# A change to a kernel

A Trainium2 kernel in Tile for eight cores. Each change is traced through the code before it is run; then its result is given, and at the end why.

## The inputs

From the reference program:

~~~python
D_MODEL = 1024
BATCH = 1
SEQ = 1024
DEPTH = 1
GRID_W = 64
CTX_LEN = 256
HEAD_DIM = 64
N_Q_HEADS = 12
N_KV_HEADS = 4
Q_PER_KV = N_Q_HEADS // N_KV_HEADS
ATTN_WIDTH = N_Q_HEADS * HEAD_DIM
KV_WIDTH = N_KV_HEADS * HEAD_DIM
N_FOURIER_GROUPS = 4
FOURIER_GROUP_DIM = 64
FOURIER_WIDTH = N_FOURIER_GROUPS * FOURIER_GROUP_DIM
MIX_WIDTH = FOURIER_WIDTH + ATTN_WIDTH
IN_WIDTH = FOURIER_WIDTH + ATTN_WIDTH + 2 * KV_WIDTH
Q_BLOCK = 128
ROPE_BASE = 10000.0
N_EXPERTS = 16
EC_CAPACITY_FACTOR = 2
D_EXPERT = 2048
N_MOD = 6
NORM_EPS = 1e-6
kernel_name = "hymba_fnet_gqa_ec_moe_dit"
_drawn_inputs = setup_float32
def setup_float32(seed: int = 0) -> dict:
    key = jax.random.key(0)
    ks = jax.random.split(key, 20)
    f32 = jnp.float32
    nrm = lambda k, shp, s: jax.random.normal(k, shp, f32) * s
    return {
        "x": nrm(ks[0], (BATCH, SEQ, D_MODEL), 1.0),
        "c": nrm(ks[1], (BATCH, D_MODEL), 1.0),
        "ctx": nrm(ks[2], (BATCH, CTX_LEN, D_MODEL), 1.0),
        "c_ctx": nrm(ks[3], (D_MODEL,), 1.0),
        "w_mod": nrm(ks[4], (DEPTH, D_MODEL, N_MOD * D_MODEL), 0.5 * D_MODEL ** -0.5),
        "b_mod": nrm(ks[5], (DEPTH, N_MOD * D_MODEL), 0.02),
        "norm_mix_g": 1.0 + nrm(ks[6], (DEPTH, D_MODEL), 0.1),
        "norm_ffn_g": 1.0 + nrm(ks[7], (DEPTH, D_MODEL), 0.1),
        "w_in": nrm(ks[8], (DEPTH, D_MODEL, IN_WIDTH), D_MODEL ** -0.5),
        "w_four": nrm(ks[9], (DEPTH, N_FOURIER_GROUPS, FOURIER_GROUP_DIM, FOURIER_GROUP_DIM), FOURIER_GROUP_DIM ** -0.5),
        "q_norm_g": 1.0 + nrm(ks[10], (DEPTH, HEAD_DIM), 0.1),
        "k_norm_g": 1.0 + nrm(ks[11], (DEPTH, HEAD_DIM), 0.1),
        "w_out": nrm(ks[12], (DEPTH, MIX_WIDTH, D_MODEL), MIX_WIDTH ** -0.5),
        "w_router": nrm(ks[13], (DEPTH, D_MODEL, N_EXPERTS), D_MODEL ** -0.5),
        "w_gate": nrm(ks[14], (DEPTH, N_EXPERTS, D_MODEL, D_EXPERT), D_MODEL ** -0.5),
        "w_up": nrm(ks[15], (DEPTH, N_EXPERTS, D_MODEL, D_EXPERT), D_MODEL ** -0.5),
        "w_down": nrm(ks[16], (DEPTH, N_EXPERTS, D_EXPERT, D_MODEL), D_EXPERT ** -0.5),
        "final_norm_g": 1.0 + nrm(ks[17], (D_MODEL,), 0.1),
    }
def setup_float32(seed=0):
    import zlib
    import numpy as np
    out = dict(_drawn_inputs(seed))
    spreads = {}
    factors = {'ctx': 8.0,
     'c_ctx': 3.504,
     'b_mod': 4.156,
     'norm_mix_g': 4.409,
     'norm_ffn_g': 3.05,
     'q_norm_g': 8.0,
     'k_norm_g': 8.0}
    for name, (base, spread) in spreads.items():
        noise = np.random.default_rng([zlib.crc32(name.encode()), seed]).standard_normal(out[name].shape)
        drawn = base * np.exp(spread * noise) if base else spread * noise
        out[name] = __import__('jax').numpy.asarray(drawn.astype(out[name].dtype))
    for name, factor in factors.items():
        out[name] = (out[name] * factor).astype(out[name].dtype)
    return out
def setup_inputs():
    return {k: jnp.asarray(v).astype(jnp.bfloat16) for k, v in setup_float32(0).items()}
~~~

## The kernel

This version passes the check below. Parts that the changes do not touch are left out, as marked.

~~~python
import numpy as np
import concourse.bass as bass
import concourse.tile as tile
from concourse import mybir
F32, F16, BF, I32 = mybir.dt.float32, mybir.dt.float16, mybir.dt.bfloat16, mybir.dt.int32
ALU = mybir.AluOpType
ACT = mybir.ActivationFunctionType
AX = mybir.AxisListType.X
GROUPS = [list(range(8))]
EPS = 1e-6
ALLAX = ("core_a", "core_b", "hbm")
def input_shard_spec():
    return {
        "c": (None, ALLAX),
        "c_ctx": (ALLAX,),
        "w_mod": (None, ALLAX, None),
        "w_four": (None, ("core_a", "core_b"), None, None),
        "w_gate": (None, ALLAX, None, None),
        "w_up": (None, ALLAX, None, None),
        "w_down": (None, ALLAX, None, None),
    }
def _rope_tables():
# ... lines 23 to 26 left out
    for ax, pos in ((0, t // 64), (1, t % 64)):
        ang = pos[:, None] * fr[None]
        o = 32 * ax
        c[:, o:o + 16] = np.cos(ang)
# ... lines 31 to 34 left out
def _bcast_dram(ap_row, n):
    return ap_row.partition_broadcast(n)
def kernel(tc, ins, outs):
    nc = tc.nc
    out = outs[0]
    V, S, P, T, SP = nc.vector, nc.scalar, nc.gpsimd, nc.tensor, nc.sync
    ident = np.eye(128)
    k = np.arange(128)
    m_, n_ = np.arange(1024)[:, None], np.arange(512)[None, :]
    ang = 2 * np.pi * ((m_ * n_) % 1024) / 1024.0
    ctab = np.concatenate([np.cos(ang) / 32, np.sin(ang) / 32], 1).astype(np.float16)
    a64 = 2 * np.pi * ((np.arange(64)[:, None] * np.arange(64)[None]) % 64) / 64.0
    cs64 = np.concatenate([np.cos(a64) / 8, -np.sin(a64) / 8], 1).astype(np.float16)
    sgn = np.stack([np.ones(128), 1.0 - 2.0 * (k & 1)]).astype(np.float32)[:, :, None]
    tok = 512 * (k[None, :, None] // 64) + 64 * np.arange(8)[:, None, None] + k[None, :, None] % 64
    tix = np.concatenate([np.full((8, 128, 16), -1024), np.broadcast_to(1023 - tok, (8, 128, 16))], 2).astype(np.int32)
    d_id32 = nc.inline_tensor(ident.astype(np.float32), name="c_id32")
    d_id16 = nc.inline_tensor(ident.astype(np.float16), name="c_id16")
    d_iota = nc.inline_tensor(np.tile(k[None], (128, 1)).astype(np.float16), name="c_iota")
# ... lines 54 to 65 left out
    with contextlib.ExitStack() as es:
        es.enter_context(with_ms)
        mp = es.enter_context(tc.tile_pool(name="m", bufs=1))
        tp = es.enter_context(tc.tile_pool(name="tmp", bufs=2))
        pp = es.enter_context(tc.tile_pool(name="ps", bufs=1, space=bass.MemoryType.PSUM))
        K = 1024
        def A(name, shape, dt, off):
            return mp.tile(shape, dt, name=name, offset=off)
        def big(nm):
            return pp.tile([128, 1024], F32, name=nm, tag="big", bufs=2)
        def big16(nm, dt):
            return pp.tile([128, 2048], dt, name=nm, tag="big", bufs=2)
        def sm(nm):
            return pp.tile([128, 512], F32, name=nm, tag="sm", bufs=4)
        def sm16(nm, dt):
            return pp.tile([128, 1024], dt, name=nm, tag="sm", bufs=4)
        cur = [160 * K]
        def PA(name, shape, dt):
            sz = int(np.prod(shape[1:])) * (4 if dt in (F32, I32) else 2)
            o = cur[0]
            cur[0] = o + (sz + 31) // 32 * 32
            return A(name, shape, dt, o)
# ... lines 88 to 106 left out
        _sm = [0]
        def SMC(n):
            o = _sm[0]
            _sm[0] += n
            assert _sm[0] <= 256
            return small[:, o:o + n]
# ... lines 113 to 144 left out
        def after(ld, target):
            tc.add_manual_dep(ld.ins, target.ins.name, mybir.DependencyInfo(mybir.DependencyClass.Sync, mybir.DependencyReason.DATA), reason="order")
# ... lines 147 to 152 left out
        c2 = tp.tile([128, 2], BF, name="c2", tag="c2", bufs=1)
        S.dma_start(c2[:, 0:1], ins["c"][0, :].unsqueeze(1))
        S.dma_start(c2[:, 1:2], ins["c_ctx"][:].unsqueeze(1))
        bm24 = tp.tile([24, 128], BF, name="bm24", tag="bm24", bufs=1)
        S.dma_start(bm24[0:16, :], ins["b_mod"][0, 0:2048].rearrange("(b p) -> b p", p=128))
        S.dma_start(bm24[16:24, :], ins["norm_mix_g"][0, :].rearrange("(b p) -> b p", p=128))
        xin = ins["x"][0]
        qkg = tp.tile([128, 2, 64], BF, name="qkg", tag="qkg", bufs=1)
# ... lines 161 to 170 left out
        P.memset(vf[:, :, 128:129], 1.0)
        eps_t = SMC(2)
        V.memset(eps_t[:, 0:1], EPS)
        V.memset(eps_t[:, 1:2], 64 * EPS)
        ss = SMC(10)
        rstd = SMC(10)
        def x_tile(t):
            pt = sm16(f"pxt{t}", BF)
            for kk in range(8):
                T.transpose(pt[:, 128 * kk:128 * kk + 128], x_sb[:, t, 128 * kk:128 * kk + 128], idbf[:])
            if t == 6:
                fst["pxt6"] = pt
                return
            if t == 0:
                fst['pxt0'] = pt
            else:
                V.tensor_copy(xT[:, :, 128 * t:128 * t + 128], pt[:].rearrange("p (k n) -> p k n", k=8))
        fst = {}
        def x_sq(t):
            junk = tp.tile([128, 1024], BF, name=f"junk{t}", tag="junk", bufs=2)
            S.activation(junk[:], x_sb[:, t, :], ACT.Square, accum_out=ss[:, t:t + 1])
        def x_rstd(a, b):
            S.activation(rstd[:, a:b], ss[:, a:b], ACT.Ln, scale=1.0 / 1024, bias=eps_t[:, 0:1])
            S.activation(rstd[:, a:b], rstd[:, a:b], ACT.Exp, scale=-0.5)
        cs = tp.tile([128, 2], F32, name="cs", tag="cs", bufs=1)
        S.activation(cs[:], c2[:], ACT.Exp, scale=-1.0)
        V.tensor_scalar(cs[:], cs[:], 1.0, None, ALU.add)
        V.reciprocal(cs[:], cs[:])
        V.tensor_tensor(cs[:], cs[:], c2[:], ALU.mult)
        c4 = tp.tile([128, 2, 2], F16, name="c4", tag="c4", bufs=1)
# ... lines 201 to 203 left out
        def warm0(n):
            pz = sm(f"pv{len(wz_)}")
            wz_.append(1)
            for _ in range(n):
                T.matmul(pz[:], idbf[:], wmod[:, 0:512], start=True, stop=True)
# ... lines 209 to 212 left out
        part1 = tp.tile([128, 32], F32, name="part1", tag="part1", bufs=1)
        ipart1 = V.tensor_reduce(part1[:].rearrange("p (b c) -> p b c", c=2), pm[:, 0:64].rearrange("p (b h c) -> p b c h", h=2, c=2), axis=AX, op=ALU.add)
        with tc.collective(replica_groups=GROUPS, shared_outs=[mod1[:]], sems=1, stream=f"s1") as cc:
            inc = cc.remote_dma_broadcast_einops(mod1[:], part1[:], remote_sem=cc.sems[0], repeat="R p f -> S p R f")
            cc.wait_inc(cc.sems[0], inc, acquire=[mod1[:]])
        gq = A("gq", [128, 2, 2, 64], F32, 52224)
        V.tensor_copy(gq[:, 0, 0, :], qkg[:, 0, :])
        V.tensor_scalar(gq[:, 1, 0, :], qkg[:, 1, :], 8.0, None, ALU.mult)
        gv = gq[:].rearrange("p k s (a f j) -> p k s a f j", a=2, f=2)
        for kq in range(2):
# ... lines 223 to 237 left out
        cs64t = tp.tile([64, 128], F16, name="cs64t", tag="cs64t", bufs=1)
        w4 = tp.tile([64, 64], BF, name="w4", tag="w4", bufs=1)
        sg = SMC(1)
        bm40 = tp.tile([40, 128], BF, name="bm40", tag="bm40", bufs=1)
        wrb = tp.tile([128, 8, 16], BF, name="wrb", tag="wrb", bufs=1)
# ... lines 243 to 250 left out
        SP.dma_start(gfin[:], _bcast_dram(ins["final_norm_g"][:], 128))
        Wg = [[None] * 4 for _ in range(2)]
        Wu = [[None] * 4 for _ in range(2)]
        Wd = [[None] * 4 for _ in range(2)]
        def load_gu(e, which, q, off):
            src = ins["w_gate" if which == 0 else "w_up"]
            t = A(f"w{which}_{e}_{q}", [128, 8, 512], BF, off)
            i = SP.dma_start(t[:], src[0, e].rearrange("(k p) f -> p k f", p=128)[:, :, 512 * q:512 * q + 512])
            (Wg if which == 0 else Wu)[e][q] = t
            return i
        def load_d(e, q, off):
            t = A(f"wd_{e}_{q}", [128, 4, 1024], BF, off)
            i = SP.dma_start(t[:], ins["w_down"][0, e].rearrange("(k p) d -> p k d", p=128)[:, 4 * q:4 * q + 4, :])
            Wd[e][q] = t
            return i
# ... lines 266 to 270 left out
        bcol = tp.tile([128, 24], F32, name="bcol", tag="bcol", bufs=1)
        V.tensor_copy(bcol[:], pb[:, 0:24])
        mcol = tp.tile([128, 16, 2], F32, name="mcolm", tag="mcolm", bufs=1)
        V.tensor_reduce(mcol[:], mod1[:].rearrange("p r (b c) -> p b c r", c=2), axis=AX, op=ALU.add)
        V.tensor_tensor(mcol[:], mcol[:], bcol[:, 0:16].unsqueeze(2).broadcast_to([128, 16, 2]), ALU.add)
        acol = tp.tile([128, 8, 2], F32, name="acol", tag="acol", bufs=1)
        V.scalar_tensor_tensor(acol[:], mcol[:, 8:16, :], 1.0, bcol[:, 16:24].unsqueeze(2).broadcast_to([128, 8, 2]), ALU.add, ALU.mult)
        sh4 = tp.tile([128, 8, 2, 2], F16, name="sh4", tag="sh4", bufs=1)
        V.tensor_copy(sh4[:, :, 0, :], mcol[:, 0:8, :])
# ... lines 280 to 283 left out
        for kk in range(8):
            S.activation(whi[:, kk, 0:256], win[:, kk, 0:256], ACT.Copy, scale=acol[:, kk, 0:1])
            V.scalar_tensor_tensor(wlo[:, kk, :], win[:, kk, 0:256], acol[:, kk, 0:1], whi[:, kk, 0:256], ALU.mult, ALU.subtract)
            if kk < 4:
                P.tensor_scalar(whi[:, kk, 256:384], win[:, kk, 256:384], acol[:, kk, 0:1], None, ALU.mult)
        for kk in range(4, 8):
            V.tensor_scalar(whi[:, kk, 256:384], win[:, kk, 256:384], acol[:, kk, 0:1], None, ALU.mult)
        S.copy(xT[:, :, 0:128], fst['pxt0'][:].rearrange('p (k n) -> p k n', k=8))
        S.copy(shw4[:], pw[0:4, 0:384])
# ... lines 293 to 299 left out
        def tabs(i2):
            for tab, s_ in ((tabS, 1), (tabC, 0)):
                P.tensor_tensor(tab[:, 2 * i2:2 * i2 + 2, 3, :], rope[:, 2 * i2:2 * i2 + 2, 64 * s_:64 * s_ + 64], gq[:, 1, s_, :].unsqueeze(1).broadcast_to([128, 2, 64]), ALU.mult)
                for t in range(2 * i2, 2 * i2 + 2):
                    P.tensor_tensor(tab[:, t, 0:3, :], rope[:, t:t + 1, 64 * s_:64 * s_ + 64].broadcast_to([128, 3, 64]), gq[:, 0, s_:s_ + 1, :].broadcast_to([128, 3, 64]), ALU.mult)
        tabs(0)
        win3 = win[:].rearrange("p k (a b) -> p k a b", b=128)
        for kk in range(8):
            P.tensor_scalar(whc[:, kk, :].rearrange("p (a b) -> p a b", a=2), win3[:, kk, 1:3, 64:128], acol[:, kk, 1:2], None, ALU.mult)
        def qkv(t):
            own, ctx = t < 4, t >= 8
# ... lines 311 to 328 left out
        def qev(t, ps):
            own, ctx = t < 4, t >= 8
            rs = rstd[:, t:t + 1]
            if own:
                V.scalar_tensor_tensor(qk[:, t, :], ps[:, 0:256], rs, shw[:, 0:256], ALU.mult, ALU.add)
            elif ctx:
                V.scalar_tensor_tensor(kraw[:, t - 4, :], ps[:, 0:64], rs, shw[:, 384:448], ALU.mult, ALU.add)
                V.scalar_tensor_tensor(vf[:, t, 64:128], ps[:, 64:128], rs, shw[:, 448:512], ALU.mult, ALU.add)
            else:
                V.scalar_tensor_tensor(kraw[:, t - 4, :], ps[:, 192:256], rs, shw[:, 192:256], ALU.mult, ALU.add)
            if not ctx:
                V.scalar_tensor_tensor(vf[:, t, 0:128], ps[:, 256:384], rs, shw[:, 256:384], ALU.mult, ALU.add)
        hss = [tp.tile([128, 8], F32, name=f"hs{i}", tag="hs", bufs=5) for i in range(5)]
        def rope_norm1(i, src, C, S_, n):
            N = 64 * n
# ... lines 344 to 350 left out
            def vw(a):
                return a.rearrange("p (m f j) -> p m f j", f=2, j=16)
# ... lines 353 to 355 left out
        def rope_norm1b(hs, sq, n):
            V.tensor_reduce(hs[:, 0:n], sq.rearrange("p (h d) -> p h d", d=64), axis=AX, op=ALU.add)
            S.activation(hs[:, 0:n], hs[:, 0:n], ACT.Ln, bias=eps_t[:, 1:2])
            S.activation(hs[:, 0:n], hs[:, 0:n], ACT.Exp, scale=-0.5)
        def rope_norm2(i, n):
            N = 64 * n
            co = 128 * max(i - 2, 0)
            hs, t1, t2 = hss[i], t1b[:, i % 2 if i < 2 else 0, co:co + N], t2b[:, co:co + N]
            V.tensor_tensor(t1, t1, t2, ALU.add)
            t13 = t1.rearrange("p (h d) -> p h d", d=64)
            V.tensor_tensor(t13, t13, hs[:, 0:n].unsqueeze(2).broadcast_to([128, n, 64]), ALU.mult)
            return t13
        def fl(ap):
            names = " ".join("abcdef"[:len(ap.shape) - 1])
            return ap.rearrange(f"p {names} -> p ({names})")
        def own1(i):
            return rope_norm1(i, fl(qk[:, 2 * i:2 * i + 2]), fl(tabC[:, 2 * i:2 * i + 2]), fl(tabS[:, 2 * i:2 * i + 2]), 8)
        def own2(i):
            t4 = rope_norm2(i, 8).rearrange("p (t h) d -> p t h d", h=4)
            for u in range(2):
                t = 2 * i + u
                S.copy(rxo[:, t, :, 0:64], t4[:, u])
                P.tensor_copy(rxo[:, t, 3, 65:128], t4[:, u, 3, 0:63])
                P.tensor_tensor(rxo[:, t, 0:3, 65:128], t4[:, u, 0:3, 0:63], rxo[:, t, 0:3, 0:63], ALU.subtract)
        def own3(i):
            pq = big16(f"pq{i}", F16)
            for u in range(2):
                for hd in range(4):
                    T.transpose(pq[:, 256 * hd + 128 * u:256 * hd + 128 * u + 128], rxo[:, 2 * i + u, hd, :], id16[:])
            S.copy(kTo[:, 256 * i:256 * i + 256], pq[:, 768:1024])
            if i:
                own3b(i, pq)
            return pq
        def own3b(i, pq):
            S.copy(qT[:, :, 256 * i:256 * i + 256], pq[:, 0:768].rearrange("p (h n) -> p h n", h=3))
        KG = [(0, 2), (2, 4), (4, 6)]
        def oth1(g):
            a, b = KG[g]
            return rope_norm1(2 + g, fl(kraw[:, a:b]), fl(tabCo[:, a:b]), fl(tabSo[:, a:b]), b - a)
        def oth2(g):
            a, b = KG[g]
            t13 = rope_norm2(2 + g, b - a)
            S.copy(rxk[:, a:b, 0:64], t13)
            P.tensor_copy(rxk[:, a:b, 65:128], t13[:, :, 0:63])
        def oth3(g):
            a, b = KG[g]
            pq = (sm16 if g == 1 else big16)(f"pqo{g}", F16)
            for u in range(a, b):
                T.transpose(pq[:, 128 * (u - a):128 * (u - a) + 128], rxk[:, u, :], id16[:])
            S.copy(kTx[:, 128 * a:128 * b], pq[:, 0:128 * (b - a)])
        def kTs(j):
            return kTo[:, 128 * j:128 * j + 128] if j < 4 else kTx[:, 128 * j - 512:128 * j - 384]
        Mcs = tp.tile([64, 128], F16, name="Mcs", tag="Mcs", bufs=1)
        def fourier_t():
            pM = sm("pM")
            T.matmul(pM[0:64, 0:64], cs64t[:, 0:64], w4[:], start=True, stop=True)
            T.matmul(pM[0:64, 64:128], cs64t[:, 64:128], w4[:], start=True, stop=True)
            pf = sm16("pf", F16)
            for t in range(8):
                T.transpose(pf[0:64, 128 * t:128 * t + 128], vf[:, t, 0:64], id16[:])
            fst["pf"] = pf
            fst["pM"] = pM
        def fourier_c():
            S.copy(Mcs[:], fst["pM"][0:64, 0:128])
            S.copy(fT[:], fst["pf"][0:64, :])
        def fourier_prep2():
            for u in range(2):
                pfc = sm(f"pfc{u}")
                for t in range(4 * u, 4 * u + 4):
                    T.matmul(pfc[:, 128 * (t - 4 * u):128 * (t - 4 * u) + 128], fT[:, 128 * t:128 * t + 128], Mcs[:], start=True, stop=True)
                S.activation(fcs[:, 4 * u:4 * u + 4, :].rearrange("p t n -> p (t n)"), pfc[:], ACT.Copy, scale=sg)
        o_tok = A("o_tok", [128, 4, 256], F16, 100 * K)
        w_out = ins["w_out"][0]
        ct = A("ct", [128, 8, 1024], F16, 16 * K)
        def mod2_mm():
            pm2 = sm("pm2")
            for b in range(32):
                T.matmul(pm2[:, 2 * b:2 * b + 2], wmod[:, 2048 + 128 * b:2176 + 128 * b], c4[:, :, 0], start=True, stop=True)
            fst['pm2'] = pm2
        def mod2_red():
            pm2 = fst['pm2']
            part2 = tp.tile([128, 32], F32, name="part2", tag="part2", bufs=1)
            V.tensor_reduce(part2[:], pm2[:, 0:64].rearrange("p (b h) -> p b h", h=2), axis=AX, op=ALU.add)
            fst["part2"] = part2
        def mod2_ag():
            part2 = fst["part2"]
            with tc.collective(replica_groups=GROUPS, shared_outs=[mod2p[:]], sems=1, stream=f"s2") as cc:
                inc = cc.remote_dma_broadcast_einops(mod2p[:], part2[:], remote_sem=cc.sems[0], repeat="R p f -> S p R f")
                cc.wait_inc(cc.sems[0], inc, acquire=[mod2p[:]])
        mqs = [tp.tile([128, 2, 4], F32, name=f"mq{hd}", tag="mq", bufs=3) for hd in range(3)]
        PTs, pos = {}, {}
        def warm(n):
            pz = sm(f"pz{len(wz_)}")
            wz_.append(1)
            for _ in range(n):
                T.matmul(pz[:], idbf[:], gfin[:, 0:512], start=True, stop=True)
        def q1(t):
            qev(t, qkv(t))
# ... lines 454 to 482 left out
        bcol2 = tp.tile([128, 40], F32, name="bcol2", tag="bcol2", bufs=1)
        V.tensor_copy(bcol2[:], pb2[:, 0:40])
        mcol2 = tp.tile([128, 32], F32, name="mcol2", tag="mcol2", bufs=1)
        imc2 = V.tensor_reduce(mcol2[:], mod2p[:].rearrange("p r b -> p b r"), axis=AX, op=ALU.add)
        V.tensor_tensor(mcol2[:], mcol2[:], bcol2[:, 0:32], ALU.add)
        g1c, sh2c, g2c = mcol2[:, 0:8], mcol2[:, 8:16], mcol2[:, 24:32]
        A2c = SMC(8)
        V.scalar_tensor_tensor(A2c, mcol2[:, 16:24], 1.0, bcol2[:, 32:40], ALU.add, ALU.mult)
        after(SP.dma_start(ct[:], d_ctab[:, :].rearrange("(t p) n -> p t n", p=128)), imc2)
        load_gu(0, 0, 0, 0)
        load_gu(0, 1, 0, 8 * K)
        onesb = tp.tile([128, 2], BF, name="onesb", tag="onesb", bufs=1)
# ... lines 495 to 527 left out
        def max_qt(hd, qt):
            mq = mqs[hd]
            pa = big(f"pa{hd}_{qt}")
            if qt < 4:
# ... lines 532 to 534 left out
                T.matmul(pa[:, 768:1024], qs, kTx[:, 0:256], start=True, stop=True)
                V.tensor_reduce(mq[:, 0, qt:qt + 1], pa[:], axis=AX, op=ALU.max)
            else:
                for u in range(4):
                    T.matmul(pa[:, 256 * u:256 * u + 256], qT[:, hd, 128 * u:128 * u + 128], kTx[:, 256:512], start=True, stop=True)
                V.tensor_reduce(mq[:, 1, :], pa[:].rearrange("p (q n) -> p q n", q=4), axis=AX, op=ALU.max)
        mns = [tp.tile([128, 4], F16, name=f"mn{hd}", tag="mn", bufs=3) for hd in range(3)]
        def max_fin1(hd):
            V.tensor_reduce(mns[hd][:], mqs[hd][:].rearrange("p a q -> p q a"), axis=AX, op=ALU.max, negate=True)
        def max_fin2(hd):
            pmr = sm(f"pmr{hd}")
            for qt in range(4):
                T.matmul(pmr[64:65, 128 * qt:128 * qt + 128], mns[hd][:, qt:qt + 1], id16[:], start=True, stop=True)
            S.copy(qT[64:65, hd, :], pmr[64:65, :])
        def st_tile(hd, j):
            if j == 0:
                PTs[hd] = A(f"PT{hd}", [128, 10, 512], F16, 64 * K + 10 * K * (hd % 2))
            pS = sm(f"pS{hd}_{j}")
            T.matmul(pS[:], kTs(j), qT[:, hd, :], start=True, stop=True)
            S.activation(PTs[hd][:, j, :], pS[:], ACT.Exp)
        def pv(hd, half):
            po = sm(f"po{hd}_{half}")
            for u in range(2):
                qt = 2 * half + u
                for kt in range(10):
                    T.matmul(po[:, 65 * u:65 * u + 65], PTs[hd][:, kt, 128 * qt:128 * qt + 128], vf[:, kt, 64:129], start=kt == 0, stop=kt == 9)
            return hd, 2 * half, 2, po
        def pv2(kts):
            if 0 in kts:
                pos[2] = big("po2")
            for kt in kts:
                for qt in range(4):
                    T.matmul(pos[2][:, 65 * qt:65 * qt + 65], PTs[2][:, kt, 128 * qt:128 * qt + 128], vf[:, kt, 64:129], start=kt == 0 and qt == 0, stop=kt == 9, skip_group_check=True)
        def evict(hd, q0, n, po):
            po4 = po[:, 0:65 * n].rearrange("p (q n) -> p q n", n=65)
            rc = tp.tile([128, 4, 1], F32, name=f"rc{hd}_{q0}", tag="rc", bufs=2)
            V.reciprocal(rc[:, 0:n], po4[:, :, 64:65])
            V.tensor_tensor(o_tok[:, q0:q0 + n, 64 * hd:64 * hd + 64], po4[:, :, 0:64], rc[:, 0:n].broadcast_to([128, n, 64]), ALU.mult)
        def fourier(bs):
            if 0 in bs:
                fst["py"] = sm("py")
            py = fst["py"]
            for b in bs:
                for a in range(8):
                    for u in range(2):
                        T.matmul(py[:, 64 * b:64 * b + 64], ct[:, a, 512 * u + 128 * b:512 * u + 128 * b + 128], fcs[:, a, 64 * u:64 * u + 64], start=(a == 0 and u == 0), stop=(a == 7 and u == 1))
        def fourier_ev():
            S.activation(o_tok[:, :, 192:256], fst["py"][:, 0:256].rearrange("p (b n) -> p b n", b=4), ACT.Copy, scale=sg)
        exs = [A(f"ex{c}", [128, 8, 64], F16, 120 * K + 1024 * c) for c in range(2)]
        mixT = [A(f"mixT{c}", [128, 8, 64], F16, 122 * K + 1024 * c) for c in range(2)]
        def send_o(c):
            ex, mx = exs[c], mixT[c]
            px = (sm16, big16)[c](f"px{c}", F16)
            for qt in range(4):
                T.transpose(px[:, 128 * qt:128 * qt + 128], o_tok[:, qt, 128 * c:128 * c + 128], id16[:])
            V.tensor_copy(ex[:].rearrange("p s j -> p (s j)"), px[:, 0:512])
            with tc.collective(replica_groups=GROUPS, shared_outs=[mx[:]], sems=1, stream=f"o{c}") as cc:
                inc = cc.remote_dma_broadcast_einops(mx[:], ex[:], remote_sem=cc.sems[0], rearrange="R p S j -> S p R j")
                cc.wait_inc(cc.sems[0], inc, acquire=[mx[:]])
        ob_ = {}
        def outproj(c, ds=range(8)):
            if c == 0 and 0 in ds:
                ob_["pO"] = [sm(f"pO{u}") for u in range(4)]
            for d in ds:
                for g in range(4):
                    ob_["i"] = T.matmul(ob_["pO"][d // 2][:, 128 * (d % 2):128 * (d % 2) + 128], wo[:, 2 * g + c, 128 * d:128 * d + 128], mixT[c][:, 2 * g:2 * g + 2, :].rearrange("p r j -> p (r j)"), start=(c == 0 and g == 0 and d % 2 == 0), stop=(c == 1 and g == 3), skip_group_check=True)
        def load_wo():
            wqv = w_out[256:1024, :].rearrange("(g r) d -> r g d", r=192)
            wo4 = wo[:].rearrange("p (g c) d -> p g c d", c=2)
            SP.dma_start(wo4[:, :, 0, :], wqv[0:128])
            SP.dma_start(wo4[0:64, :, 1, :], wqv[128:192])
            SP.dma_start(wo4[64:128, :, 1, :], w_out[0:256, :].rearrange("(g r) d -> r g d", r=64))
        def load_w0(q):
            load_gu(0, 0, q, 16 * K * q)
            load_gu(0, 1, q, 16 * K * q + 8 * K)
# ... lines 610 to 664 left out
        wr = tp.tile([128, 8, 16], F32, name="wr", tag="wr", bufs=1)
        wA = tp.tile([128, 8, 16], F32, name="wA", tag="wA", bufs=1)
# ... lines 667 to 669 left out
        P.tensor_copy(wr[:], wrb[:])
        P.tensor_tensor(wA[:], wr[:], A2c.unsqueeze(2).broadcast_to([128, 8, 16]), ALU.mult)
        st_tile(1, 8)
        max_fin2(2)
# ... lines 674 to 686 left out
        T.matmul(psw2[:, 0:16], one1[:], shr[:], start=True, stop=True)
        shwr = SMC(16)
        S.copy(shwr, psw2[:, 0:16])
        st_tile(2, 3)
# ... lines 691 to 714 left out
        def mix(d):
            V.scalar_tensor_tensor(x1T[:, d, :], ob_["pO"][d // 2][:, 128 * (d % 2):128 * (d % 2) + 128], g1c[:, d:d + 1], xoT[:, d, :], ALU.mult, ALU.add)
            S.activation(sqT[:, d, :], x1T[:, d, :], ACT.Square)
        def route(d):
            T.matmul(pL[:, 0:16], x1T[:, d, :], wA[:, d, :], start=d == 0, stop=d == 7)
        def sumsq(d):
            T.matmul(pQ[:, 0:1], sqT[:, d, :], onesb[:, 0:1], start=d == 0, stop=d == 7)
# ... lines 722 to 727 left out
        outproj(1, (6,))
        sumsq(1)
        route(1)
        outproj(1, (7,))
        mix(6)
        mix(7)
        route(2)
        sumsq(2)
        route(3)
        sumsq(3)
        route(4)
        sumsq(4)
        sumsq(5)
        route(5)
        sumsq(6)
        sumsq(7)
        s2 = SMC(1)
        S.activation(s2, pQ[:, 0:1], ACT.Ln, scale=1.0 / 1024, bias=eps_t[:, 0:1])
        route(6)
        route(7)
        px1h = [sm("px1a"), sm("px1b")]
        for d in range(8):
            T.transpose(px1h[d // 4][:, 128 * (d % 4):128 * (d % 4) + 128], x1T[:, d, :], id32[:])
        S.activation(s2, s2, ACT.Exp, scale=-0.5)
        lm = SMC(2)
        lg = SMC(16)
        V.scalar_tensor_tensor(lg, pL[:, 0:16], s2, shwr, ALU.mult, ALU.add)
        aff = tp.tile([128, 8, 4], F32, name="aff", tag="aff", bufs=1)
        V.tensor_reduce(lm[:, 0:1], lg, axis=AX, op=ALU.max, negate=True)
        S.activation(lg, lg, ACT.Exp, bias=lm[:, 0:1], accum_out=lm[:, 1:2])
        S.activation(xnb[:], px1h[1][:], ACT.Copy, scale=s2)
        V.reciprocal(lm[:, 1:2], lm[:, 1:2])
        lg3 = lg.rearrange("p (s f) -> p s f", f=2)
        P.tensor_scalar(aff[:, :, 2:4], lg3, lm[:, 1:2], None, ALU.mult)
        kf = SMC(16)
        V.tensor_scalar(kf, lg, lm[:, 1:2], 1e-30, ALU.mult, ALU.max)
        ki = kf.bitcast(I32)
        V.tensor_tensor(ki, ki, tixt[:, 0:16], ALU.bitwise_and)
        V.tensor_tensor(aff[:, :, 0:2].bitcast(I32), ki.rearrange("p (s f) -> p s f", f=2), tixt[:, 16:32].rearrange("p (s f) -> p s f", f=2), ALU.bitwise_or)
        V.tensor_scalar(xna[:], px1h[0][:], s2, None, ALU.mult)
        with tc.collective(replica_groups=GROUPS, shared_outs=[affo[:]], sems=1, stream=f"s4") as cc:
            inc = cc.remote_dma_broadcast_einops(affo[:], aff[:], remote_sem=cc.sems[0], rearrange="R p S f -> S p R f")
            cc.wait_inc(cc.sems[0], inc, acquire=[affo[:]])
        for u in range(2):
            S.copy(x1[:, 512 * u:512 * u + 512], px1h[u][:])
        for u in range(2):
            hv = h2all[:, :, 512 * u:512 * u + 512]
            with tc.collective(replica_groups=GROUPS, shared_outs=[hv], sems=1, stream=f"s5{u}") as cch:
                inch = cch.remote_dma_broadcast_einops(hv, (xna, xnb)[u][:], remote_sem=cch.sems[0], repeat="R p f -> S p R f")
                cch.wait_inc(cch.sems[0], inch, acquire=[hv])
        pzr = sm("pzr")
        for _ in range(3):
            T.matmul(pzr[:], idbf[:], gfin[:, 0:512], start=True, stop=True)
        oneh = A("oneh", [128, 8, 2, 128], BF, 156 * K)
        iaff = V.tensor_copy(rnk[:, 0, :].unsqueeze(2), affo[:, :, 0:1])
        aff2 = tp.tile([128, 8, 2, 2], BF, name="aff2", tag="aff2", bufs=1)
        gat = SMC(2)
        rsum = SMC(18)
        kc = SMC(8)
        kc0 = SMC(5)
        P.memset(kc0[:, 0:2], 192.0)
        P.memset(kc0[:, 2:5], 128.0)
        cmpi = {}
        for b in range(8):
            P.memset(kc[:, b:b + 1], 1023.0 - 128 * b)
        def rank_rows(e):
            if e == 0:
                pBh = [sm("pB0a"), sm("pB0b")]
            else:
                pB = big(f"pB{e}")
            for r in range(8):
                T.transpose(pBh[r // 4][:, 128 * (r % 4):128 * (r % 4) + 128] if e == 0 else pB[:, 128 * r:128 * r + 128], affo[:, r, e:e + 1].broadcast_to([128, 128]), id32[:])
            rowb = A(f"rowb{e}", [128, 1024], F32, (148 + 4 * e) * K)
            if e == 0:
                S.copy(rowb[:, 0:512], pBh[0][:])
                V.tensor_copy(rowb[:, 512:1024], pBh[1][:])
            else:
                S.copy(rowb[:], pB[:])
            return rowb
        def rank_cmp(e, rowb, ts=range(8)):
            Ms = {}
            for t in ts:
                M = A(f"M{e}_{t}", [128, 1024], BF, (128 + 2 * t if t < 5 else 132 + 2 * t) * K)
                if e == 0 and t < 3:
                    w_ = 1024 if t < 2 else 640
                    if t == 2:
                        V.tensor_scalar(M[:, 640:1024], rowb[:, 640:1024], affo[:, t, e:e + 1], 0.0, ALU.is_lt, ALU.add, accum_out=rsum[:, 16:17])
                    S.activation(M[:, 128 * t:w_], rowb[:, 128 * t:w_], ACT.Sign, scale=-1.0, bias=affo[:, t, e:e + 1], accum_out=rsum[:, t:t + 1])
                elif e == 0:
                    cmpi[t] = V.tensor_scalar(M[:, 384:1024], rowb[:, 384:1024], affo[:, t, e:e + 1], None, ALU.is_lt)
                else:
                    V.tensor_scalar(M[:, 128 * t:1024], rowb[:, 128 * t:1024], affo[:, t, e:e + 1], 0.0, ALU.is_lt, ALU.add, accum_out=rsum[:, 8 + t:9 + t])
                Ms[t] = M
            if e == 0:
                V.tensor_scalar(rsum[:, 16:17], rsum[:, 16:17], -1.0, 192.0, ALU.mult, ALU.add)
                V.tensor_scalar(rnk[:, 0, 0:3], rsum[:, 0:3], -0.5, 511.5, ALU.mult, ALU.add)
                V.tensor_tensor(rnk[:, 0, 2:3], rnk[:, 0, 2:3], rsum[:, 16:17], ALU.add)
            else:
                V.tensor_tensor(rnk[:, 1, :], kc, rsum[:, 8:16], ALU.subtract)
            return Ms
        def rank_cnt(e, Ms):
            pk = sm(f"pk{e}")
            if e == 0:
                pz0 = sm("pz0_")
            mms = [(t, i) for t in ([3, 0, 4, 5, 6, 1, 7, 2] if e == 0 else range(8)) for i in (range(max(t + 1, 1) if t < 3 or e else 3, 8))]
            prev = None
            for n, (t, i) in enumerate(mms):
                if e == 0 and t != prev and t in (3, 0, 4, 5, 6):
                    T.matmul(pz0[:], idbf[:], gfin[:, 0:512], start=True, stop=True)
                prev = t
                T.matmul(pk[:, i:i + 1], Ms[t][:, 128 * i:128 * i + 128], onesb[:, 1:2] if e == 0 and (t < 2 or t == 2 and i < 5) else onesb[:, 0:1], start=n == 0, stop=n == len(mms) - 1, skip_group_check=True)
            if e == 0:
                for n in range(3):
                    T.matmul(pz0[:], idbf[:], gfin[:, 0:512], start=True, stop=True)
                V.tensor_tensor(rnk[:, 0, 3:8], pk[:, 3:8], kc0, ALU.add)
                V.tensor_tensor(rnk[:, 0, 1:3], pk[:, 1:3], rnk[:, 0, 1:3], ALU.add)
            else:
                V.tensor_tensor(rnk[:, 1, 1:8], pk[:, 1:8], rnk[:, 1, 1:8], ALU.add)
            for t in range(8):
                V.tensor_scalar(oneh[:, t, e, :], iota[:], rnk[:, e, t:t + 1], None, ALU.is_equal)
        def dispatch(e):
            pDs = [sm(f"pD{e}_{hf}") for hf in range(2)]
            for t in range(8):
                for dd in range(4):
                    d = dd % 2
                    T.matmul(pDs[dd // 2][:, 128 * d:128 * d + 128], h2all[:, t, 128 * dd:128 * dd + 128], oneh[:, t, e, :], start=t == 0 and d == 0, stop=t == 7, skip_group_check=True)
            for hf in range(4):
                if hf < 2:
                    pD = pDs[hf]
                else:
                    pD = sm(f"pD{e}_{hf}")
                    for d in range(2):
                        for t in range(8):
                            dd = 2 * hf + d
                            T.matmul(pD[:, 128 * d:128 * d + 128], h2all[:, t, 128 * dd:128 * dd + 128], oneh[:, t, e, :], start=t == 0, stop=t == 7)
                for d in range(2):
                    dd = 2 * hf + d
                    if d:
                        S.activation(xeT[:, dd, 128 * e:128 * e + 128], pD[:, 128 * d:128 * d + 128], ACT.Identity, scale=A2c[:, dd:dd + 1], bias=sh2c[:, dd:dd + 1])
                    else:
                        V.tensor_scalar(xeT[:, dd, 128 * e:128 * e + 128], pD[:, 128 * d:128 * d + 128], A2c[:, dd:dd + 1], sh2c[:, dd:dd + 1], ALU.mult, ALU.add)
        def finish_route(e):
            pgt = sm(f"pgt{e}")
            for t in range(8):
                T.matmul(pgt[:, 0:2], oneh[:, t, e, :], aff2[:, t, :, e], start=t == 0, stop=t == 7)
            V.tensor_reduce(gat[:, e:e + 1], pgt[:, 0:2], axis=AX, op=ALU.add)
            pg = sm16(f"poh{e}", BF)
            for t in range(8):
                T.transpose(pg[:, 128 * t:128 * t + 128], oneh[:, t, e, :], idbf[:])
            V.tensor_copy(ohT[:, e, :], pg[:])
        hidT = [None, None]
        def gate_up(e, q):
            if q == 0:
                hidT[e] = hid0 if e == 0 else A("hidT1", [128, 16, 128], BF, h2o)
            pG = sm(f"pG{e}_{q}")
            pU = big(f"pU{e}_{q}")
            for f in range(4):
                for kk in range(8):
                    T.matmul(pG[:, 128 * f:128 * f + 128], Wg[e][q][:, kk, 128 * f:128 * f + 128], xeT[:, kk, 128 * e:128 * e + 128], start=kk == 0, stop=kk == 7)
            for f in range(4):
                for kk in range(8):
                    T.matmul(pU[:, 128 * f:128 * f + 128], Wu[e][q][:, kk, 128 * f:128 * f + 128], xeT[:, kk, 128 * e:128 * e + 128], start=kk == 0, stop=kk == 7)
            sg_t = tp.tile([128, 512], F32, name=f"sg{e}_{q}", tag="junk", bufs=2)
            S.activation(sg_t[:], pG[:], ACT.Silu)
            V.tensor_tensor(hidT[e][:, 4 * q:4 * q + 4, :].rearrange("p f s -> p (f s)"), sg_t[:], pU[:, 0:512], ALU.mult)
        rb0 = rank_rows(0)
        M0 = rank_cmp(0, rb0)
        for q in range(4):
            if q:
                load_gu(1, 0, q, 64 * K + 16 * K * q)
            i1 = load_gu(1, 1, q, 64 * K + 16 * K * q + 8 * K)
            if q == 0:
                after(i1, cmpi[7])
        g2r = A("g2r", [128, 1024], F16, xoff)
        pg2 = [sm(f"pg2{u}") for u in range(2)]
        rb1 = rank_rows(1)
        for kk in range(8):
            T.transpose(pg2[kk // 4][:, 128 * (kk % 4):128 * (kk % 4) + 128], g2c[:, kk:kk + 1].broadcast_to([128, 128]), id32[:])
        for u in range(2):
            S.copy(g2r[:, 512 * u:512 * u + 512], pg2[u][:])
        rank_cnt(0, M0)
        V.tensor_copy(aff2[:, :, 0, :], affo[:, :, 2:4])
        V.tensor_tensor(aff2[:, :, 1, :], affo[:, :, 2:4], aff2[:, :, 0, :], ALU.subtract)
        dispatch(0)
        M1 = rank_cmp(1, rb1)
        gate_up(0, 0)
        gate_up(0, 1)
        rank_cnt(1, M1)
        gate_up(0, 2)
        dispatch(1)
        gate_up(0, 3)
        for q in range(4):
            load_d(0, q, 128 * K + 8 * K * q)
        for e in range(2):
            finish_route(e)
        for q in range(4):
            load_d(1, q, 8 * K * q)
        for q in range(4):
            gate_up(1, q)
        ye = A("ye", [128, 2, 1024], BF, 64 * K)
        zall = A("zall", [128, 8, 1024], BF, 68 * K)
        rall = A("rall", [128, 8], F32, 86 * K)
        x2 = A("x2", [128, 1024], F32, 88 * K)
        zm = A("zm", [128, 1024], BF, 92 * K)
        oall = A("oall", [128, 8, 1024], BF, 96 * K)
        CH = [(0, 256), (256, 256), (512, 256), (768, 128), (896, 128)]
        fs = SMC(6)
        nh_ = SMC(1)
        P.memset(nh_, -0.5)
        rcv = {}
        def down(ci, es=(0, 1)):
            o, w = CH[ci]
            for e in es:
                pY = sm(f"pY{ci}_{e}")
                for f in range(16):
                    T.matmul(pY[:, 0:w], hidT[e][:, f, :], Wd[e][f // 4][:, f % 4, o:o + w], start=f == 0, stop=f == 15)
                S.activation(ye[:, e, o:o + w], pY[:, 0:w], ACT.Copy, scale=gat[:, e:e + 1])
        def combine(ci, act=False):
            o, w = CH[ci]
            po_ = 32 * K + o * 16
            part = A(f"part{ci}", [128, 8, w], BF, po_)
            recv = A(f"recv{ci}", [128, 8, w], BF, po_ + 16 * K)
            n = 512 // w
            for r0 in range(0, 8, n):
                pC = sm(f"pC{ci}_{r0}")
                for r in range(r0, r0 + n):
                    for e in range(2):
                        T.matmul(pC[:, w * (r - r0):w * (r - r0) + w], ohT[:, e, 128 * r:128 * r + 128], ye[:, e, o:o + w], start=e == 0, stop=e == 1)
                (S.copy if act or (r0 // n) % 2 else V.tensor_copy)(part[:, r0:r0 + n, :].rearrange("p r w -> p (r w)"), pC[:, 0:n * w])
            with tc.collective(replica_groups=GROUPS, shared_outs=[recv[:]], sems=1, stream=f"r{ci}") as cc:
                inc = cc.remote_dma_broadcast_einops(recv[:], part[:], remote_sem=cc.sems[0], rearrange="R p S f -> S p R f")
                cc.wait_inc(cc.sems[0], inc, acquire=[recv[:]])
            rcv[ci] = recv
        def square(ci):
            o, w = CH[ci]
            junk = tp.tile([128, 512], BF, name=f"junkC{ci}", tag="junk", bufs=2)
            S.activation(junk[:, 0:w], x2[:, o:o + w], ACT.Square, accum_out=fs[:, ci:ci + 1])
        ysum = {}
        def settle_sum(ci):
            o, w = CH[ci]
            if ci < 2:
                acc4 = A(f"acc4{ci}", [128, 4, 256], F32, 112 * K)
                rc_ = rcv[ci]
                V.tensor_tensor(acc4[:], rc_[:, 0:4, :], rc_[:, 4:8, :], ALU.add)
                V.tensor_tensor(acc4[:, 0:2], acc4[:, 0:2], acc4[:, 2:4], ALU.add)
                V.tensor_tensor(acc4[:, 0], acc4[:, 0], acc4[:, 1], ALU.add)
                ysum[ci] = acc4[:, 0, :]
            else:
                pA = big(f"pA{ci}")
                for r in range(8):
                    T.matmul(pA[:, 0:w], idbf[:], rcv[ci][:, r, :], start=r == 0, stop=r == 7)
                ysum[ci] = pA[:, 0:w]
        def settle_post(ci):
            o, w = CH[ci]
            V.tensor_tensor(x2[:, o:o + w], ysum[ci], g2r[:, o:o + w], ALU.mult)
            V.tensor_tensor(x2[:, o:o + w], x2[:, o:o + w], x1[:, o:o + w], ALU.add)
            V.tensor_tensor(zm[:, o:o + w], x2[:, o:o + w], gfin[:, o:o + w], ALU.mult)
            square(ci)
        def settle(ci):
            settle_sum(ci)
            settle_post(ci)
        def send_z(o, wz):
            with tc.collective(replica_groups=GROUPS, shared_outs=[zall[:, :, o:o + wz]], sems=1, stream=f"z{o}") as cc:
                inc = cc.remote_dma_broadcast_einops(zall[:, :, o:o + wz], zm[:, o:o + wz], remote_sem=cc.sems[0], repeat="R p f -> S p R f")
                cc.wait_inc(cc.sems[0], inc, acquire=[zall[:, :, o:o + wz]])
        down(0)
        down(1, (0,))
        combine(0)
        down(1, (1,))
        down(2, (0,))
        combine(1, act=True)
        settle(0)
        send_z(0, 256)
        down(2, (1,))
        down(3, (0,))
        combine(2, act=True)
        settle_sum(1)
        down(3, (1,))
        down(4, (0,))
        settle_post(1)
        send_z(256, 256)
        combine(3)
        down(4, (1,))
        settle_sum(2)
        combine(4)
        settle_post(2)
        send_z(512, 256)
        settle(3)
        settle(4)
        send_z(768, 256)
        V.tensor_reduce(fs[:, 5:6], fs[:, 0:5], axis=AX, op=ALU.add)
        V.tensor_scalar(fs[:, 5:6], fs[:, 5:6], 1.0 / 1024, EPS, ALU.mult, ALU.add)
        P.tensor_tensor(fs[:, 5:6], fs[:, 5:6], nh_, ALU.pow)
        with tc.collective(replica_groups=GROUPS, shared_outs=[rall[:]], sems=1, stream="rst") as cc:
            inc = cc.remote_dma_broadcast_einops(rall[:].unsqueeze(2), fs[:, 5:6], remote_sem=cc.sems[0], repeat="R p f -> S p R f")
            cc.wait_inc(cc.sems[0], inc, acquire=[rall[:]])
        for r in range(8):
            V.tensor_scalar(oall[:, r, :], zall[:, r, :], rall[:, r:r + 1], None, ALU.mult)
            if r < 2:
                SP.dma_start(out[0, 64 * r:64 * (r + 1), :], oall[0:64, r, :])
            if r % 2:
                for h_ in ((0, 1) if r > 1 else (1,)):
                    SP.dma_start(out[0, 512 * h_ + 64 * (r - 1):512 * h_ + 64 * (r + 1), :].rearrange("(r j) d -> j r d", j=64), oall[64 * h_:64 * h_ + 64, r - 1:r + 1, :])
~~~

## The check

Each version is built for the chip and then run in the instruction-level simulator with its race detector on. The run must end, and the outputs must be finite and agree with the reference within bounds. A version can fail by a data race, a semaphore race, a deadlock, NaN or inf, wrong values, a read of memory that it has not written, or a refusal by the build. The simulator fills memory that was never written with NaN and refuses most reads of bytes that still belong to an earlier tile. Tile gives a tile its slot at its first write; tiles of one tag take their slots in the order in which the code first writes them, while other ready work may be reordered; a deadlock over slots is found when the kernel is built. The race detector takes semaphore waits and drains, with what follows from them, as order. Queue order serves between TensorE's matmuls and transposes, except in the row-tile case below; on another engine it does not order a compute instruction's write after an earlier compute instruction's read, whatever the distance. It also counts as data races, when nothing orders them, two engines on one PSUM bank and 32-partition quadrant, reads included; two matmuls from different row tiles of one tiling mode into one bank and quadrant; and two Pool instructions in which different Q7 cores both read or both write the same 16 partitions, the cores being counted from each operand's start partition. A wait on an engine's compute instruction covers its earlier compute instructions. Most reads of SBUF or PSUM bytes last written under another tensor's name are refused, padding included.

## Change 1, to the kernel above

~~~diff
--- before.py
+++ after.py
@@ -925,15 +925,15 @@
         for q in range(4):
             gate_up(1, q)
         ye = A("ye", [128, 2, 1024], BF, 64 * K)
-        zall = A("zall", [128, 8, 1024], BF, 68 * K)
+        zall32 = A("zall", [128, 8, 513], F32, 68 * K)
+        zall = zall32[:].bitcast(BF)
         rall = A("rall", [128, 8], F32, 86 * K)
         x2 = A("x2", [128, 1024], F32, 88 * K)
-        zm = A("zm", [128, 1024], BF, 92 * K)
+        zm32 = A("zm", [128, 513], F32, 92 * K)
+        zm = zm32[:].bitcast(BF)
         oall = A("oall", [128, 8, 1024], BF, 96 * K)
         CH = [(0, 256), (256, 256), (512, 256), (768, 128), (896, 128)]
         fs = SMC(6)
-        nh_ = SMC(1)
-        P.memset(nh_, -0.5)
         rcv = {}
         def down(ci, es=(0, 1)):
             o, w = CH[ci]
@@ -987,9 +987,9 @@
             settle_sum(ci)
             settle_post(ci)
         def send_z(o, wz):
-            with tc.collective(replica_groups=GROUPS, shared_outs=[zall[:, :, o:o + wz]], sems=1, stream=f"z{o}") as cc:
-                inc = cc.remote_dma_broadcast_einops(zall[:, :, o:o + wz], zm[:, o:o + wz], remote_sem=cc.sems[0], repeat="R p f -> S p R f")
-                cc.wait_inc(cc.sems[0], inc, acquire=[zall[:, :, o:o + wz]])
+            with tc.collective(replica_groups=GROUPS, shared_outs=[zall32[:, :, o // 2:(o + wz) // 2]], sems=1, stream=f"z{o}") as cc:
+                inc = cc.remote_dma_broadcast_einops(zall32[:, :, o // 2:(o + wz) // 2], zm32[:, o // 2:(o + wz) // 2], remote_sem=cc.sems[0], repeat="R p f -> S p R f")
+                cc.wait_inc(cc.sems[0], inc, acquire=[zall32[:, :, o // 2:(o + wz) // 2]])
         down(0)
         down(1, (0,))
         combine(0)
@@ -1014,15 +1014,13 @@
         send_z(512, 256)
         settle(3)
         settle(4)
-        send_z(768, 256)
-        V.tensor_reduce(fs[:, 5:6], fs[:, 0:5], axis=AX, op=ALU.add)
-        V.tensor_scalar(fs[:, 5:6], fs[:, 5:6], 1.0 / 1024, EPS, ALU.mult, ALU.add)
-        P.tensor_tensor(fs[:, 5:6], fs[:, 5:6], nh_, ALU.pow)
-        with tc.collective(replica_groups=GROUPS, shared_outs=[rall[:]], sems=1, stream="rst") as cc:
-            inc = cc.remote_dma_broadcast_einops(rall[:].unsqueeze(2), fs[:, 5:6], remote_sem=cc.sems[0], repeat="R p f -> S p R f")
-            cc.wait_inc(cc.sems[0], inc, acquire=[rall[:]])
+        V.tensor_reduce(zm32[:, 512:513], fs[:, 0:5], axis=AX, op=ALU.add)
+        send_z(768, 258)
+        S.activation(fs[:, 5:6], eps_t[:, 0:1], ACT.Ln)
+        S.activation(rall[:].unsqueeze(2), zall32[:, :, 512:513], ACT.Ln, scale=1.0 / 1024, bias=eps_t[:, 0:1])
+        S.activation(rall[:], rall[:], ACT.Exp, scale=-0.5)
         for r in range(8):
-            V.tensor_scalar(oall[:, r, :], zall[:, r, :], rall[:, r:r + 1], None, ALU.mult)
+            V.tensor_scalar(oall[:, r, :], zall[:, r, 0:1024], rall[:, r:r + 1], None, ALU.mult)
             if r < 2:
                 SP.dma_start(out[0, 64 * r:64 * (r + 1), :], oall[0:64, r, :])
             if r % 2:
~~~

### Trace

1. The diff, hunk by hunk.
- `zall` becomes a bf16 view of `zall32`, [128, 8, 513] F32 at 68 K, and `zm` a bf16 view of `zm32`, [128, 513] F32 at 92 K.
- `nh_ = SMC(1)` and its Pool memset go.
- `send_z` sends and acquires F32 slices `o // 2:(o + wz) // 2`.
- The tail reduces `fs[:, 0:5]` into `zm32[:, 512:513]`, sends with `send_z(768, 258)`, adds a Ln into `fs[:, 5:6]`, and makes `rall` by Ln then Exp on ScalarE. The Pool `pow`, the mean arithmetic and the collective "rst" go.
- The output product reads `zall[:, r, 0:1024]`.

2. Does the growth run into a neighbour? `zall32` takes 8 × 513 × 4 = 16416 bytes from 69632, so it ends at 86048. `rall` starts at 88064. `zm32` takes 2052 bytes from 94208 and ends at 96260, or 96288 when rounded up to 32; `oall` starts at 98304. `ye` ends at 65536 + 4096 = 69632, where `zall32` begins, and `x2` ends at 94208, where `zm32` begins. No two live tail buffers overlap.

3. Do the extra bytes touch an older tile with different readers? The printed loads put gate quarter 1 of expert 1 at 80 K to 88 K and up quarter 1 at 88 K to 96 K. The old `zall` ended at 84 K, inside the first, and the old `zm` ended at 94 K, inside the second. The 32 and 4 added bytes fall in the same two old tiles. Their readers are the matmuls of `gate_up(1, 1)`, so for these two tiles the release conditions are the same as before. `rall` at 86 K also lies in the gate quarter. Its first local writer is now ScalarE's Ln, which reads data received much later than those matmuls, and the slot release is tracked in any case.

4. Do the views index what they should? A row of 513 F32 becomes 1026 bf16 elements. In `settle_post`, chunk 0 writes `zm[:, 0:256]`, bytes 0 to 511 of the row; chunk 2 writes 512:768, bytes 1024 to 1535; chunk 4 writes 896:1024, bytes 1792 to 2047. The F32 column 512 is bytes 2048 to 2051, outside all of them. Row r of `zall32` starts at 2052 × r, a multiple of 4, so bf16 and F32 operands are both aligned. The view is an access pattern of one tensor, so bytes are read and written under one name. The same form of view is used by `ki = kf.bitcast(I32)`, though there with equal element size. Here the last dimension is contiguous, so a halved element size doubles only that count.

5. Do the sends cover all bytes once? `send_z(0, 256)` sends F32 columns 0:128, `send_z(256, 256)` 128:256, and `send_z(512, 256)` 256:384. `send_z(768, 258)` sends 384:(1026 // 2 = 513), which is 129 columns. Together that is 0:513, disjoint. Source slice [128, 129] and destination slice [128, 8, 129] fit `R p f -> S p R f`; for o = 0 they are [128, 128] and [128, 8, 128]. Both sides are F32, so there is no cast. Two finite bf16 values seen as one F32 have the exponent of the upper value and stay finite, and a copy keeps the bits.

6. Is each sent byte written first? Before `send_z(0, 256)` stands `settle(0)`; before `send_z(256, 256)` stands `settle_post(1)`; before `send_z(512, 256)` stands `settle_post(2)`. Before the last send, `settle(3)` and `settle(4)` write bf16 768:1024, and the new reduction writes F32 column 512. The last is placed above `send_z(768, 258)`, so the collective reads after it by tracked dependency. An earlier send still in flight reads other bytes of `zm32`, hence no overlap with the reduction's write.

7. What feeds the reduction? `square(ci)` writes `fs[:, ci:ci + 1]` through `accum_out` for ci = 0, 1, 2, 3, 4, called by settle(0), settle_post(1), settle_post(2), settle(3), settle(4). All five columns exist. The output is F32, so the sum loses no width. VectorE reads SBUF and writes SBUF, which is legal.

8. Could the added table-priming Ln disturb something? It reads `eps_t[:, 0:1]`, memset to 1e-6 early and still read as the router's bias, and writes about −13.8 to `fs[:, 5:6]`. Column 5 has no reader now: the three old ones are removed. It neighbours columns 0:5 but does not overlap the reduction's input. The value is finite. It closes as harmless.

9. Does the new normalisation give the old number? The old value was (sum / 1024 + 1e-6)^(−0.5), then broadcast. Now each receiver has the raw sums of all eight cores in `zall32[:, r, 512]`. Ln with `scale=1.0 / 1024` and the bias computes ln(sum / 1024 + 1e-6), since the Trainium skill's ScalarE page gives func(scale · in + bias). Exp with −0.5 gives the same reciprocal root. The bias is per partition and the same on all. Shapes: `zall32[:, :, 512:513]` is [128, 8, 1] and `rall[:].unsqueeze(2)` is [128, 8, 1]. The argument is positive, so no NaN arises. That page puts Exp's measured error at up to 165 ULP, negligible beside a bf16 product.

10. Are the receive and the uses ordered? `cc.wait_inc(..., acquire=[zall32[:, :, 384:513]])` names column 512, so Ln is behind the last arrival. The Exp rewrites `rall` in place on the same engine. ScalarE needs a completion wait for such a read after write, and Tile tracks both as accesses to the tile `rall`. `V.tensor_scalar` reads `rall[:, r:r + 1]` after Exp. For r = 0, 3 and 7, `zall[:, r, 0:1024]` spans all four acquired ranges, and the sum's F32 column 512 is left out, so `oall[:, r, :]` also has matching width 1024.

11. What went with the removed blocks? The Pool `pow` had `nh_` as its only partner and no printed reader remains. The small tile gives up one column, so its 256 limit moves away. The "rst" collective brought only `rall`; `z768` now carries its data under its own semaphore, with its own wait. No later printed write reuses `zm32`, so the source of the last send is stable to the end.

12. Weighing: no step found a fault. The riskiest new access is the Ln's read of `zall32[:, :, 512:513]`, remote data that rides on the widened send. It is closed by `V.tensor_reduce(zm32[:, 512:513], ...)` standing before `send_z(768, 258)` and by the acquire reaching column 513. A remaining doubt is how the builder tracks a view to a narrower type. The forecast is that the version passes.

Verdict before the run: it passes the check (chance of passing: 88 in 100).

### Result

The version passed the check.

## Why change 1 passed

A near version produced NaN or inf:

~~~text
concourse.bass_interp.WorkerFailure: Worker process crashed during simulation: 6 (exit code 1), 8 (exit code 1)
Worker 6 raised bass_rust.NonfiniteError: zm_2438 has 2 nan elements, 0.006056201550387597%
(The other workers' errors are in this exception's `raised`, and on stderr.)
~~~

From that version to this one:

~~~diff
--- before.py
+++ after.py
@@ -926,8 +926,10 @@
             gate_up(1, q)
         ye = A("ye", [128, 2, 1024], BF, 64 * K)
-        zall = A("zall", [128, 8, 1026], BF, 68 * K)
+        zall32 = A("zall", [128, 8, 513], F32, 68 * K)
+        zall = zall32[:].bitcast(BF)
         rall = A("rall", [128, 8], F32, 86 * K)
         x2 = A("x2", [128, 1024], F32, 88 * K)
-        zm = A("zm", [128, 1026], BF, 92 * K)
+        zm32 = A("zm", [128, 513], F32, 92 * K)
+        zm = zm32[:].bitcast(BF)
         oall = A("oall", [128, 8, 1024], BF, 96 * K)
         CH = [(0, 256), (256, 256), (512, 256), (768, 128), (896, 128)]
@@ -986,7 +988,7 @@
             settle_post(ci)
         def send_z(o, wz):
-            with tc.collective(replica_groups=GROUPS, shared_outs=[zall[:, :, o:o + wz]], sems=1, stream=f"z{o}") as cc:
-                inc = cc.remote_dma_broadcast_einops(zall[:, :, o:o + wz], zm[:, o:o + wz], remote_sem=cc.sems[0], repeat="R p f -> S p R f")
-                cc.wait_inc(cc.sems[0], inc, acquire=[zall[:, :, o:o + wz]])
+            with tc.collective(replica_groups=GROUPS, shared_outs=[zall32[:, :, o // 2:(o + wz) // 2]], sems=1, stream=f"z{o}") as cc:
+                inc = cc.remote_dma_broadcast_einops(zall32[:, :, o // 2:(o + wz) // 2], zm32[:, o // 2:(o + wz) // 2], remote_sem=cc.sems[0], repeat="R p f -> S p R f")
+                cc.wait_inc(cc.sems[0], inc, acquire=[zall32[:, :, o // 2:(o + wz) // 2]])
         down(0)
         down(1, (0,))
@@ -1013,8 +1015,8 @@
         settle(3)
         settle(4)
-        V.tensor_reduce(zm[:, 1024:1026].bitcast(F32), fs[:, 0:5], axis=AX, op=ALU.add)
+        V.tensor_reduce(zm32[:, 512:513], fs[:, 0:5], axis=AX, op=ALU.add)
         send_z(768, 258)
         S.activation(fs[:, 5:6], eps_t[:, 0:1], ACT.Ln)
-        S.activation(rall[:].unsqueeze(2), zall[:, :, 1024:1026].bitcast(F32), ACT.Ln, scale=1.0 / 1024, bias=eps_t[:, 0:1])
+        S.activation(rall[:].unsqueeze(2), zall32[:, :, 512:513], ACT.Ln, scale=1.0 / 1024, bias=eps_t[:, 0:1])
         S.activation(rall[:], rall[:], ACT.Exp, scale=-0.5)
         for r in range(8):
~~~

The place where this could most easily have broken is the fp32 sum of squares that rides in the same row as the bf16 values. In the near version the row was a bf16 tile, `A("zm", [128, 1026], BF, 92 * K)`, and the sum was written through `zm[:, 1024:1026].bitcast(F32)`. Its two halves then belong to a bf16 tensor. The low half of an fp32 number can be any 16 bits, a bf16 NaN pattern among them. The message says "zm_2438 has 2 nan elements, 0.006056201550387597%". That is 2 of 33024 elements, and 33024 is 128 × 258, exactly the bf16 slice of `send_z(768, 258)`, so the finiteness check reads the sent operand at its own dtype.

In the passing version the tile is `A("zm", [128, 513], F32, 92 * K)`, the sum goes to `zm32[:, 512:513]` whole, and `send_z` sends `zm32[:, o // 2:(o + wz) // 2]`, [128, 129] fp32. The bf16 pairs seen as fp32 take their exponent from the upper bf16 value, so finite values stay finite; the sum is a finite fp32. The bytes are the same; only the dtype under which they are checked changed. The deciding rule comes from the message. It names no column, but the elements can only be low halves: the upper half of a finite fp32 sum is finite as bf16, and a NaN among the bf16 data, which both versions compute alike, would have made the passing version fail too.

On a chip. No chip run of this version is shown, and a pass in the simulator leaves that open.

The trace in hindsight. The forecast was right. Step 5 decided it: "Two finite bf16 values seen as one F32 have the exponent of the upper value and stay finite". With step 7's fp32 output it closes the real risk, though the trace never asked what a bf16 view of the sum's low half would look like. The pass settles step 12's doubt about "how the builder tracks a view to a narrower type" for build and simulator. Recounted: 8 × 513 × 4 = 16416, end 86048 below 88064; 2052 bytes from 94208 end at 96260 below 98304; 258 / 2 = 129 columns. Step 2's "No two live tail buffers overlap" is shown only for the printed offsets: those of `g2r` (`xoff`), `hidT1` (`h2o`), `x1` and `gfin` are set in left-out lines.

To carry over. When fp32 data is packed beside bf16 data for one transfer, check the dtype of the operand that is sent: pairs of finite bf16 values read as fp32 stay finite, while the low half of an fp32 value read as bf16 can be a NaN pattern that the simulator's finiteness check refuses.
